# A change to a kernel

A Trainium2 kernel in raw Bass. Each change is traced through the code before it is run; then its result is given, and at the end why.

## The inputs

From the reference program:

~~~python
D_MODEL = 1024
BATCH = 1
SEQ = 256
DEPTH = 2
MEM_LEN = 256
N_BRANCHES = 4
MIX_WIDTH = D_MODEL // N_BRANCHES
HEAD_DIM = 64
MIX_HEADS = MIX_WIDTH // HEAD_DIM
NSA_CMP_LEN = 32
NSA_CMP_STRIDE = 16
NSA_SLC_LEN = 64
NSA_TOP_N = 8
NSA_WINDOW = 512
Q_BLOCK = 128
FORCE_BONUS = 1e4
N_BUCKETS = 32
MAX_DISTANCE = 128
RET_CHUNK = 128
ROPE_BASE = 10000.0
RET_NORM_EPS = 1e-5
RWKV_DECAY_LORA = 32
RWKV_AAA_LORA = 32
RWKV_GATE_LORA = 64
RWKV_GN_EPS = 64e-5
RWKV_SIZES = (MIX_WIDTH, MIX_WIDTH, MIX_WIDTH, RWKV_DECAY_LORA, RWKV_AAA_LORA, RWKV_GATE_LORA)
RWKV_COLS = sum(RWKV_SIZES)
CONV_WIDTH = 3
XA_HEADS = 4
XA_HEAD_DIM = D_MODEL // XA_HEADS
D_FF = 4 * D_MODEL
IN_SIZES = (MIX_WIDTH, 6 * HEAD_DIM, 3 * MIX_HEADS, 4 * MIX_WIDTH, RWKV_COLS, 3 * MIX_WIDTH, N_BRANCHES * D_MODEL)
IN_COLS = sum(IN_SIZES)
RMS_EPS = 1e-6
NEG_INF = -1e30
N_EVEN = (DEPTH + 1) // 2
N_ODD = DEPTH // 2
EPS = 1e-6
LRU_WIDTH = D_MODEL // 2
LRU_BLOCKS = 8
CONV_W = 4
LRU_C = 8.0
def setup_inputs(seed=0):
    out = dict(first_inputs(seed))
    for name, value in second_inputs(seed + 1).items():
        if name != "x":
            out[name + "_2"] = value
    return out
def setup_inputs(seed=0):
    import zlib
    import numpy as np
    out = dict(_drawn_inputs(seed))
    spreads = {}
    factors = {'nsa_cmp_pe': 5.785,
     'ret_norm_g': 5.321,
     'rwkv_w2': 3.366,
     'rwkv_a0': 2.883,
     'rwkv_k_k': 5.744,
     'rwkv_k_a': 4.569,
     'rwkv_ln_g': 5.78,
     'rwkv_ln_b': 6.197,
     'ln_xa_pre': 2.961,
     'ln_xa_post': 2.781,
     'ln_mlp_pre': 3.108,
     'ln_mlp_post': 3.304,
     'norm_mix_2': 6.098,
     'norm_ffn_2': 5.494,
     'norm_final_2': 8.184,
     'ev_conv_b_2': 6.596,
     'ev_ga_w_2': 3.684,
     'ev_ga_b_2': 27.174,
     'ev_gx_b_2': 8.0,
     'ev_f_b_2': 62.812,
     'od_gate_b_2': 8.0,
     'od_head_norm_2': 25.347}
    for name, (base, spread) in spreads.items():
        noise = np.random.default_rng([zlib.crc32(name.encode()), seed]).standard_normal(out[name].shape)
        drawn = base * np.exp(spread * noise) if base else spread * noise
        out[name] = jnp.asarray(drawn.astype(out[name].dtype))
    for name, factor in factors.items():
        out[name] = (out[name] * factor).astype(out[name].dtype)
    return out
~~~

## The kernel

This version passes the check below. Parts that the changes do not touch are left out, as marked.

~~~python
import math
from contextlib import ExitStack
import numpy as np
import concourse.bass as bass
from concourse import mybir
F32 = mybir.dt.float32
U32 = mybir.dt.uint32
I32 = mybir.dt.int32
ALU = mybir.AluOpType
ACT = mybir.ActivationFunctionType
AX = mybir.AxisListType.X
P = 128
D = 1024
T = 256
NT = T // P
KD = D // P
DEPTH = 2
HD = 64
# ... lines 19 to 41 left out
    half = NBUCKET // 2
# ... lines 43 to 53 left out
PARAM_AT = dict(zip(PARAMS, np.cumsum([0] + list(PARAMS.values())).tolist()))
# ... lines 55 to 61 left out
EVEN_SLABS = [(2560, 2568)] + slabs_of(2560)
ODD_SLABS = [(3072, 3088)] + slabs_of(3072)
# ... lines 64 to 88 left out
    o["ev_w_in_2"] = tiled(f["ev_w_in_2"][0], EVEN_SLABS)
    o["od_w_in_2"] = tiled(f["od_w_in_2"][0], ODD_SLABS)
# ... lines 91 to 177 left out
        self.sem = ctx.enter_context(nc.semaphore(name))
# ... lines 179 to 185 left out
def build(nc, a, out):
# ... lines 187 to 193 left out
    def sem(name):
        return count_of(name).sem
    def value(s, count):
        return count if loop.reg is None else loop.reg * s.per_round + count
    def up(name, by=1):
        s = count_of(name)
        s.posted += by
        if loop.reg is not None:
            loop.touched[(s, "")] = s.per_round
        return by
    def at(name):
        return value(count_of(name), count_of(name).posted)
# ... lines 206 to 229 left out
    with ctx:
        x = sb("x", [P, NT, D])
        hT = sb("hT", [P, KD, T])
        fbT = sb("fbT", [P, 8 * UNIT])
        bias = fbT[:, 0:2048].rearrange("p (t a c s) -> p t a c s", t=NT, a=2, c=2)
# ... lines 235 to 239 left out
        slabA = sb("slabA", [P, 2, 4096])
# ... lines 241 to 244 left out
        ps = ctx.enter_context(nc.psum_tensor("ps", [P, 8, 512], F32))
        stat = sb("stat", [P, 64])
        st2 = sb("st2", [P, 64])
        def U(n, units=1, off=0, size=None, parts=P):
            size = units * UNIT if size is None else size
            return work[0:parts, n * UNIT + off:n * UNIT + off + size]
# ... lines 251 to 258 left out
        def param(name, pattern, parts=P, **sizes):
# ... lines 260 to 270 left out
        fb = prm[0:8, PARAM_AT["fb"]:PARAM_AT["fb"] + 1]
# ... lines 272 to 279 left out
        load, key, by_size, rank_f = (fbT[:, 6688 + 8 * i:6696 + 8 * i] for i in range(4))
# ... lines 281 to 322 left out
        def halves_of(n, half=0):
# ... lines 324 to 405 left out
        class Ring:
# ... lines 407 to 410 left out
            def load(self, sp, parts, end=None):
                n, b = self.loaded, self.loaded % len(self.bufs)
                self.loaded += 1
                self.ends.append(end or (self.used, 1))
                if n >= len(self.bufs):
                    name, by = self.ends[n - len(self.bufs)]
                    sp.wait_ge(sem(name), due("sp", name, by))
                full = f"{self.name}_full{b}"
                for dst, src in parts:
                    sp.dma_start(dst(self.bufs[b]), src).then_inc(sem(full), up(full, 16))
            def take(self, pe, parts=1):
                b = self.taken % len(self.bufs)
                self.taken += 1
                full = f"{self.name}_full{b}"
                pe.wait_ge(sem(full), due("pe", full, 16 * parts))
                return self.bufs[b]
        ringA, ringB = (Ring(n, [buf[:, i, :] for i in range(2)]) for n, buf in (("slabA", slabA), ("slabB", slabB)))
        up_rings = (Ring("up_a", [slabA[:, 0, :], slabA[:, 1, :]], "up_a"), Ring("up_b", [fbT[:, 0:4096]], "up_b"))
        down_rings = (Ring("down_a", [slabB[:, 0, :], slabB[:, 1, :]], "down_a"), Ring("down_b", [fbT[:, 4096:6144]], "down_b"))
        def block_of(w, start, width, parts=P):
            return bass.AP(tensor=w.tensor, offset=w.offset + start, ap=[[width, parts], [1, width]])
        def cols(w, slabs, c0):
            n = dict(slabs)[c0] - c0
            return (lambda s: s[:, 0:KD * n]), block_of(w, start_of(slabs, c0), KD * n)
        def kview(slab, n):
            return slab[:, 0:KD * n].rearrange("p (k n) -> p k n", k=KD)
# ... lines 437 to 443 left out
        def _(sp):
            def linear(w, n, ends, first=0):
                for c0, end in zip(range(first, n, 512), ends):
                    ringA.load(sp, [cols(w, slabs_of(n), c0)], end)
            def groups(n):
                return "proj_ready", n
            def whole(s):
                return s
            def ffn_steps(steps, gated, w13, w2, last=None):
                for n in range(steps + 1):
                    if n < steps and gated:
                        ringA.load(sp, [(whole, w13[n])], ("hidden_psum", 2) if n < plain_steps(gated) else ("up_products", 4))
                    elif n < steps and n % 2 == 0:
                        ringA.load(sp, [(whole, w13[n // 2])], ("hidden_psum", 4) if n < plain_steps(gated) else ("up_products", 4))
                    if n:
                        ringB.load(sp, [(whole, w2[n - 1])], last if n == steps else None)
            for t in range(NT):
                sp.dma_start(x[:, t, :], a["x"][0, t * P:(t + 1) * P, :]).then_inc(sem(f"x_loaded{t}"), up(f"x_loaded{t}", 16))
                if t == 0:
                    sp.dma_start(cst[:, 0:C_RMASK], a["consts"][:, 0:C_RMASK]).then_inc(sem("ident_loaded"), up("ident_loaded", 16))
            sp.dma_start(prm[:, 0:GAIN_W], a["params"][:, 0:GAIN_W]).then_inc(sem("gains_loaded"), up("gains_loaded", 16))
            for l in range(DEPTH):
                w = a["w_in"][l]
                for c0, n in ((0, 4), (KS0, 3)):
                    ringA.load(sp, [cols(w, IN_SLABS, c0)], groups(n))
                ringA.load(sp, [(lambda s: s[:, 0:3 * CMP_STRIDE * HD], a["nsa_cmp_w"][l])], ("cmp_psum", 1))
                for c0, n in ((RET0, 2), (RET0 + 512, 2), (CONV0, 2), (CONV0 + 512, 1), (RWKV0, 4), (RWKV0 + 512, 3)):
                    ringA.load(sp, [cols(w, IN_SLABS, c0)], groups(n))
                for i, m in enumerate(SIDE):
                    for half in range(2):
                        ringA.load(sp, [cols(w, IN_SLABS, GATE0 + m * D + half * 512)], groups(4) if (i, half) == (3, 0) else None)
                        if half == 0:
                            ringB.load(sp, [(whole, a["w_branch"][l, m])], ("side_psum", KD))
                rows = (None, ("rows_psum", 2))
                linear(a["w_mix_out"][l], D, rows)
                of_last_gates = 2
                for c0, n in ((0, of_last_gates + 2), (512, 4)):
                    ringA.load(sp, [cols(a["xa_wkv"][l], slabs_of(2 * D), c0)], groups(n))
                linear(a["xa_wq"][l], D, 2 * [groups(4)])
                linear(a["xa_wkv"][l], 2 * D, 2 * [groups(4)], first=D)
# ... lines 484 to 495 stand in the diff
            def id_of(g, side):
                r = g // UPS + PAIRS * side
                if r not in of:
                    of[r] = sp.value_load(expert[:, r:r + 1], min_val=0, max_val=NEXP - 1)
                return of[r]
            def up_slab(g, side):
                if g < PAIRS * UPS:
                    up_rings[side].load(sp, [(whole, a["od_exp_w13"][bass.ds(id_of(g, side), 1), g % UPS, :, :].rearrange("e p n -> p (e n)"))])
            def down_slab(g, side):
                if g < PAIRS * UPS:
                    down_rings[side].load(sp, [(whole, a["od_exp_w2_2"][bass.ds(id_of(g, side), 1), g % UPS, :, :].rearrange("e p n -> p (e n)"))])
# ... lines 507 to 515 left out
            for t in (1, 0):
                sp.wait_ge(sem("result_rows"), due("sp", "result_rows"))
                sp.dma_start(out[0, t * P:(t + 1) * P, :], x[:, t, :]).then_inc(sem("result_out"), up("result_out", 16))
            sp.wait_ge(sem("result_out"), due("sp", "result_out", 32))
# ... lines 520 to 522 left out
        def _(pool):
            def row(ap1, parts):
                return bass.AP(tensor=ap1.tensor, offset=ap1.offset, ap=[[0, parts], [1, ap1.shape[0]]])
# ... lines 526 to 538 left out
            with nc.allow_non_contiguous_dma(reason="rows for every partition"):
# ... lines 540 to 543 left out
                pool.wait_ge(sem("slabA_full1"), 16)
                pool.dma_start(prm[:, GAIN_W:PARAM_W], a["params"][:, GAIN_W:PARAM_W]).then_inc(sem("params_loaded"), up("params_loaded", 16))
                pool.dma_start(fbT[:, 0:2048], a["bias"]).then_inc(sem("bias_table"), up("bias_table", 16))
# ... lines 547 to 562 left out
        def _(pe):
# ... lines 564 to 569 left out
            def group(pieces):
                g = proj["pe"]
                proj["pe"] += 1
                if proj["held"] == PROJ:
                    pe.wait_ge(sem("proj_free"), due("pe", "proj_free"))
                else:
                    proj["held"] += 1
# ... lines 577 to 582 stand in the diff
                proj["pe"] += 1
                if side.get("plain", 0):
                    side["plain"] -= 1
                    proj["held"] += 1
                    pe.wait_ge(sem("side_gate"), due("pe", "side_gate"))
                elif proj["held"] == PROJ:
                    pe.wait_ge(sem("proj_free"), due("pe", "proj_free"))
                else:
                    proj["held"] += 1
                return g % PROJ
            def seven(w, tokens, ws, ts_, turned=False):
# ... lines 594 to 599 left out
                for part in (factors[0:4], factors[4:7]):
                    g = next_bank()
                    for c, (lhs, rhs) in enumerate(part):
# ... lines 603 to 607 left out
                    last.then_inc(sem("proj_ready"), up("proj_ready"))
            def chT(slab, n, c0, width, dst=0):
                v = kview(slab, n)
                return (lambda k: v[:, k, c0:c0 + width]), (lambda k: hT[:, k, :]), width, dst, T
            def rowsof(slab, n, c0, width, t, dst=0, src=None):
                v, s = kview(slab, n), (hT if src is None else src)
                return (lambda k: s[:, k, t * P:(t + 1) * P]), (lambda k: v[:, k, c0:c0 + width]), P, dst, width
# ... lines 615 to 625 left out
            def split_groups(groups, then_T):
                first = proj["pe"]
                for g in range(first, first + len(groups)):
                    if proj["held"] == PROJ:
                        pe.wait_ge(sem("proj_free"), due("pe", "proj_free"))
                    else:
                        proj["held"] += 1
                proj["pe"] += len(groups)
                for t in range(NT):
                    if t:
                        norm_T(then_T, [t])
                    take_hT(1)
                    for g, pieces in enumerate(groups, first):
                        for p, (lhs, rhs, rows, c0, n) in enumerate(pieces):
                            for k in range(KD):
                                if g == first and p == 0 and k == KD // 2:
                                    take_hT(1)
                                last = mm(ps[0:rows, g % PROJ, c0 + t * P:c0 + (t + 1) * P], lhs(k), hT[:, k, t * P:(t + 1) * P], start=(k == 0), stop=(k == KD - 1))
                        if t:
                            last.then_inc(sem("proj_ready"), up("proj_ready"))
# ... lines 646 to 655 left out
            def nsa(l):
# ... lines 657 to 659 left out
                s = ringA.take(pe)
                split_groups([[chT(s, KS0, c0, P)] for c0 in (Q0, Q0 + P, KV0)], hrows)
# ... lines 662 to 665 left out
                s = ringA.take(pe)
                group([chT(s, n, 0, P)])
                group([chT(s, n, P, P)])
# ... lines 669 to 671 left out
                cw = ringA.take(pe)
# ... lines 673 to 682 left out
                vc = U(4, off=320, size=HD, parts=NCMP)
# ... lines 684 to 711 left out
            def next_inputs(i):
                if i % 2 == 0:
                    side["slab"] = ringA.take(pe)
# ... lines 715 to 717 left out
                elif i < 6:
                    group([chT(s, 512, 256 * (i % 2) + P * j, P, T * j) for j in range(2)])
                else:
                    group([chT(s, 256, P * j, P, T * j) for j in range(2)])
            def rwkv_inputs(i):
                if i % 4 == 0:
                    side["slab"] = ringA.take(pe)
                n = 512 if i < 4 else CONV0 - RWKV0 - 512
                group([chT(side["slab"], n, P * (i % 4), P)])
# ... lines 727 to 898 left out
                pe.wait_ge(sem("proj_free"), due("pe", "proj_free", proj["held"]))
# ... lines 900 to 906 left out
                    pe.wait_ge(sem("proj_free"), due("pe", "proj_free"))
# ... lines 908 to 961 left out
                        pe.wait_ge(sem("proj_free"), due("pe", "proj_free"))
                        pe.wait_ge(sem("side_gate"), due("pe", "side_gate", 2 * len(gate_pairs) + 2))
                rows_out(merged, column=merged_columns)
            def cross():
# ... lines 966 to 997 left out
                pe.wait_ge(sem("proj_free"), due("pe", "proj_free", proj["held"]))
# ... lines 999 to 1010 left out
                rows_out(xo, then_T=hrows, turned=columns_out)
            def ffn(steps, gated, edges):
                def hidden_of(i, s, tokens):
                    for j in range(2):
                        for w in range(1 + gated):
                            v = s[:, 2048 * w:2048 * (w + 1)].rearrange("p (k n) -> p k n", k=KD)
                            for k in range(KD):
                                if (i, j, w, k) == (0, 0, 0, KD // 2):
                                    take_hT(1)
                                last = mm(ps[:, plain_bank(i, j, gated), w * T + tokens.start:w * T + tokens.stop], v[:, k, j * P:(j + 1) * P], hT[:, k, tokens],
# ... lines 1021 to 1023 left out
                def up_products(i, w, s, part):
                    a = s[:, 2048 * w:2048 * (w + 1)].rearrange("p (h k n) -> p h k n", h=2, k=4)
                    b = hT.rearrange("p (h k) t -> p h k t", h=2)
# ... lines 1027 to 1035 left out
                    for c, (lhs, rhs) in enumerate(factors[4 * part:4 * part + 4]):
# ... lines 1037 to 1041 left out
                def down_products(i, w2, c0, c1):
                    he, hs, ws = hidden_of_step(i), hidden_sums(i), down_sums(i)
                    if c0 == 0:
                        pe.wait_ge(sem("sums_ready"), due("pe", "sums_ready", 2))
                    for b, lhs, rhs in ((4, he[:, 2, :], w2[:, 1, 0:512]), (5, hs[:, 3, :], w2[:, 1, 512:D]), (6, he[:, 3, :], ws[:, 3, :]), (7, hs[:, 0, :], ws[:, 0, :]),
                                        (2, hs[:, 1, :], ws[:, 1, :]), (3, hs[:, 2, :], ws[:, 2, :]), (1, he[:, 0, :], w2[:, 0, 0:512]))[c0:c1]:
# ... lines 1048 to 1059 left out
                def down_slab():
                    return ringB.take(pe).rearrange("p (j n) -> p j n", j=2)
                begun = plain_steps(gated)
                slabs_at = (ringA.taken, ringB.taken)
                taken = []
                def up_slab(i):
                    if gated or i % 2 == 0:
                        taken.append(ringA.take(pe))
                    return taken[-1] if gated else taken[i // 2][:, 2048 * (i % 2):2048 * (i % 2 + 1)]
                slabs = []
                for t in range(NT):
                    if t:
                        norm_T(hrows, [t])
# ... lines 1073 to 1114 left out
            def dense_pair():
                for n in range(2 * UPS + 1):
                    if n < 2 * UPS:
                        s = up_rings[n % 2].take(pe)
                        for j in range(2):
                            for w in range(2):
                                v = s[:, 2048 * w:2048 * (w + 1)].rearrange("p (k n) -> p k n", k=KD)
                                for k in range(KD):
                                    last = mm(ps[:, 2 * (n % 2) + j, w * T:(w + 1) * T], v[:, k, j * P:(j + 1) * P], hT[:, k, :], start=(k == 0), stop=(k == KD - 1))
# ... lines 1124 to 1147 left out
            hrows = U(14, 2).rearrange("p (n d) -> p n d", n=NT)
            for l in range(DEPTH):
                norm_T(hrows, [0])
                nsa(l)
                retention()
                rwkv(l)
                merge()
# ... lines 1155 to 1163 stand in the diff
            s = ringA.take(pe)
            for j in range(4):
                group([chT(s, 512, P * j, P)])
            gd = fbT[:, 0:1024].rearrange("p (w c n) -> p w c n", w=2, c=4)
            xc = U(13).rearrange("p (c t) -> p c t", c=4)
            pe.wait_ge(sem("lru_conv"), due("pe", "lru_conv"))
            pe.wait_ge(sem("lru_gate_loaded"), due("pe", "lru_gate_loaded", 16))
# ... lines 1171 to 1174 left out
            s = ringA.take(pe)
            for j in range(4):
                group([chT(s, 512, P * j, P)])
            s = ringA.take(pe)
# ... lines 1179 to 1207 left out
            def out_rows(t, half, ks):
                if half == len(slabs):
                    slabs.append(kview(ringA.take(pe), 512))
# ... lines 1211 to 1236 left out
            out_rows(1, 1, range(KD // 2))
            norm_T(hrows, [0])
            out_rows(1, 1, range(KD // 2, KD)).then_inc(sem("sum_psum"), up("sum_psum"))
            ffn(FF2 // STEP, True, "sum_psum")
            norm_T(hrows, [0])
            def rows_inputs(i):
# ... lines 1243 to 1252 stand in the diff
                    group([chT(s, 512, 256 * half + P * j, P, T * j) for j in range(2)])
                    if half == 0:
                        pe.wait_ge(sem("gla_inputs"), due("pe", "gla_inputs"))
                        for h in range(H):
                            last = mm(banks(4, 2)[:, h * T:(h + 1) * T], gw2[:, h * P:(h + 1) * P], lrT, start=True, stop=True)
                        last.then_inc(sem("gla_in_psum"), up("gla_in_psum"))
# ... lines 1259 to 1300 left out
            def gla_rows_out():
                slabs = []
                gla_turn(0)
                for t in range(NT):
                    gla_turned(t)
                    for half in range(2):
                        if half and not t:
                            gla_turn(1)
                        if not t:
                            slabs.append(kview(ringA.take(pe), 512))
                        for k in range(KD):
                            if t and half and k == KD // 2:
                                norm_T(hrows, [0])
# ... lines 1314 to 1318 left out
            def keep_busy(n):
                for _ in range(n):
# ... lines 1321 to 1326 left out
            def logits(t, half):
                take_hT(1)
                for k in range(4 * half, 4 * half + 4):
                    last = mm(ps[:, t, 0:NEXP], hT[:, k, t * P:(t + 1) * P], routw[:, k, :], start=(k == 0), stop=(k == KD - 1))
# ... lines 1331 to 1349 left out
            def up_a(g, part):
# ... lines 1351 to 1358 left out
                for c, (lhs, rhs) in enumerate(factors[4 * part:4 * part + 4]):
# ... lines 1360 to 1382 left out
            def down_a(g):
# ... lines 1384 to 1388 left out
                for c, (lhs, rhs) in enumerate(((he[:, 0, 0, :], w2[:, 0, 0]), (he[:, 0, 1, :], w2[:, 1, 0]), (hs[:, 3, :], w2[:, 1, 1]), (he[:, 1, 1, :], ws[:, 3]),
# ... lines 1390 to 1418 left out
            def turn_spread(parts):
                pe.wait_ge(sem("pick_gates"), due("pe", "pick_gates", len(parts) * NT))
# ... lines 1421 to 1515 left out
        def _(act):
            def A(o, i, f=ACT.Copy, **kw):
                nc.scalar.activation(o, i, f, **kw).then_inc(sem("act_order"), up("act_order"))
                act.wait_ge(sem("act_order"), at("act_order"))
            def take():
                act.wait_ge(sem("proj_ready"), due("act", "proj_ready"))
                b = proj["act"] % PROJ
                proj["act"] += 1
                return ps[:, b, :]
            def side_gates(n):
                for u in range(gated["act"], gated["act"] + n):
# ... lines 1527 to 1531 left out
                    nc.scalar.activation(half[:, T:2 * T], ps[:, side_bank(u), T:2 * T], ACT.Copy).then_inc(sem("side_gate"), up("side_gate"))
# ... lines 1533 to 1537 left out
            def paired_gates():
                while proj["act"] % PROJ != gate_pairs[0] % PROJ:
                    proj["act"] += 1
                for i, u in enumerate(gate_pairs):
                    for c in (slice(0, 4), slice(4, 7)):
                        nc.scalar.activation(gate_products(i)[:, c, :], take()[:, 0:(c.stop - c.start) * P].rearrange("p (c t) -> p c t", t=P), ACT.Copy).then_inc(sem("proj_free"), up("proj_free"))
                        act.wait_ge(sem("proj_free"), at("proj_free"))
# ... lines 1545 to 1549 left out
                    for j in range(2):
# ... lines 1551 to 1553 left out
                        nc.scalar.activation(half[:, T:2 * T], ps[:, b, j * T:(j + 1) * T], ACT.Copy).then_inc(sem(done), up(done))
# ... lines 1555 to 1563 left out
            def two_heads(dst, h, p, scale=1.0, done=True):
                A(dst[:, h, :], p[0:HD, 0:T], scale=scale)
                nc.scalar.activation(dst[:, h + 1, :], p[HD:P, 0:T], ACT.Copy, scale=scale).then_inc(sem("proj_free"), up("proj_free"))
                act.wait_ge(sem("proj_free"), at("proj_free"))
            def load_root():
                A(stat[:, 60:61], stat[:, 60:61], ACT.Sqrt)
            def mean_square(rows, m):
                A(U(12), rows, ACT.Square, accum_out=m)
                nc.scalar.activation(m, m, ACT.Sqrt, scale=1.0 / D, bias=eps).then_inc(sem("mean_square"), up("mean_square"))
# ... lines 1573 to 1593 left out
            def ffn_products(steps, gated):
# ... lines 1595 to 1600 left out
                for i in range(plain_steps(gated), steps):
                    for w in range(1 + gated):
                        p = products_in(i, w, gated)
                        for part, c in enumerate((slice(0, 4), slice(4, 7))):
                            act.wait_ge(sem("up_products"), due("act", "up_products"))
                            nc.scalar.activation(p[:, c, :], ps[:, up_bank(i, w, part, steps), 0:(c.stop - c.start) * P].rearrange("p (c t) -> p c t", t=P), ACT.Copy).then_inc(sem("products_out"), up("products_out"))
# ... lines 1607 to 1612 left out
                    if i == steps - 2:
                        act.wait_ge(sem("slabB_used"), accumulated)
                        nc.scalar.activation(U(12, size=512), ps[:, 1, :], ACT.Copy).then_inc(sem("products_out"), up("products_out"))
# ... lines 1616 to 1621 left out
            for l in range(DEPTH):
# ... lines 1623 to 1629 left out
                def columns(dst):
                    nc.scalar.activation(dst, take()[:, 0:T], ACT.Copy).then_inc(sem("proj_free"), up("proj_free"))
                    act.wait_ge(sem("proj_free"), at("proj_free"))
                for i in range(2):
                    columns(qT[:, i, :])
                two_heads(U(3, parts=HD, size=512).rearrange("p (b t) -> p b t", b=2), 0, take())
                nc.scalar.activation(stat[:, 60:61], stat[:, 60:61], ACT.Copy).then_inc(sem("cmp_inputs"), up("cmp_inputs"))
                act.wait_ge(sem("cmp_inputs"), at("cmp_inputs"))
                nc.scalar.activation(vr[:, :, 0:HD], take()[:, 0:2 * HD].rearrange("p (t c) -> p t c", t=NT), ACT.Copy).then_inc(sem("proj_free"), up("proj_free"))
                act.wait_ge(sem("proj_free"), at("proj_free"))
# ... lines 1640 to 1646 left out
                A(vr[:, :, HD:P], p[:, :, 0:HD])
                nc.scalar.activation(U(4, off=512, size=24).rearrange("p (t c) -> p t c", t=NT), p[:, :, HD:HD + 12], ACT.Sigmoid).then_inc(sem("proj_free"), up("proj_free"))
                act.wait_ge(sem("proj_free"), at("proj_free"))
                nc.scalar.activation(stat[:, 60:61], stat[:, 60:61], ACT.Copy).then_inc(sem("nsa_inputs"), up("nsa_inputs"))
                act.wait_ge(sem("nsa_inputs"), at("nsa_inputs"))
                qk, vg = (U(i).rearrange("p (t c) -> p t c", t=NT) for i in (6, 7))
                def next_inputs(i):
                    p, dst = take(), qk[:, i, :] if i < 2 else U(14 + (i - 4) // 2, off=512 * (i % 2), size=512)
                    if i in (2, 3):
                        A(vg[:, i - 2, 0:MW], p[:, 0:MW])
                        nc.scalar.activation(vg[:, i - 2, MW:2 * MW], p[:, MW:2 * MW], ACT.Silu).then_inc(sem("proj_free"), up("proj_free"))
                        act.wait_ge(sem("proj_free"), at("proj_free"))
                    else:
                        nc.scalar.activation(dst, p, ACT.Copy).then_inc(sem("proj_free"), up("proj_free"))
                        act.wait_ge(sem("proj_free"), at("proj_free"))
                for t in range(NT):
                    for kind, n in enumerate((NCMP, (t + 1) * P, (t + 1) * P)):
                        softmax(n)
                        next_inputs(3 * t + kind)
                nc.scalar.activation(stat[:, 60:61], stat[:, 60:61], ACT.Copy).then_inc(sem("ret_inputs"), up("ret_inputs"))
                act.wait_ge(sem("ret_inputs"), at("ret_inputs"))
                next_inputs(6)
                nc.scalar.activation(stat[:, 60:61], stat[:, 60:61], ACT.Copy).then_inc(sem("conv_inputs"), up("conv_inputs"))
                act.wait_ge(sem("conv_inputs"), at("conv_inputs"))
                act.wait_ge(sem("rwkv_z_cleared"), due("act", "rwkv_z_cleared"))
                for i in range(7):
# ... lines 1673 to 1675 left out
                    if i in (3, 6):
                        nc.scalar.activation(stat[:, 60:61], stat[:, 60:61], ACT.Copy).then_inc(sem("rwkv_inputs"), up("rwkv_inputs"))
# ... lines 1678 to 1680 left out
                A(lora[0:32], lora[0:32], ACT.Tanh)
# ... lines 1682 to 1684 left out
                for b, name, dst in ((4, "rwkv_w0", rw_w), (5, "rwkv_a0", rw_a)):
                    for hp in range(2):
                        done = "rwkv_sigmoids" if b == 5 and hp else "act_order"
                        nc.scalar.activation(dst[:, hp, :], ps[:, b, hp * T:(hp + 1) * T], ACT.Sigmoid, bias=vecs[name][:, l, hp:hp + 1]).then_inc(sem(done), up(done))
# ... lines 1689 to 1691 left out
                A(rw_before, rw_before, ACT.Exp)
                A(rw_factor, rw_factor, ACT.Exp)
                A(rw_up, rw_cs, ACT.Exp)
# ... lines 1695 to 1705 left out
                for i in range(2):
                    nc.scalar.activation(xk[:, 2 * i:2 * i + 2, :].rearrange("p c t -> p (c t)"), take(), ACT.Copy).then_inc(sem("proj_free"), up("proj_free"))
                    act.wait_ge(sem("proj_free"), at("proj_free"))
                for u in range(cross_units):
# ... lines 1710 to 1713 left out
                    for c in (slice(0, 4), slice(4, 7)):
                        if u > 1 and c.start == 0:
                            act.wait_ge(sem("unit_taken"), due("act", "unit_taken"))
                        nc.scalar.activation(unit_products(u)[:, c, :], take()[:, 0:(c.stop - c.start) * P].rearrange("p (c t) -> p c t", t=P), ACT.Copy).then_inc(sem("proj_free"), up("proj_free"))
                        act.wait_ge(sem("proj_free"), at("proj_free"))
                    units_out.append(count_of("proj_free").posted)
                act.wait_ge(sem("unit_taken"), due("act", "unit_taken", 2))
                for t in range(NT):
                    act.wait_ge(sem("cross_out_psum"), due("act", "cross_out_psum"))
                    nc.scalar.activation(xo[:, :, t * P:(t + 1) * P], banks(2 * t, 2).rearrange("p (c t) -> p c t", c=KD), ACT.Copy).then_inc(sem("cross_out"), up("cross_out"))
                    act.wait_ge(sem("cross_out"), at("cross_out"))
                after("rows_psum", True)
                ffn_products(FF1 // STEP, False)
                after("rows_psum", True)
# ... lines 1728 to 1739 stand in the diff
            nc.scalar.activation(stat[:, 60:61], stat[:, 60:61], ACT.Copy).then_inc(sem("even_inputs"), up("even_inputs"))
            act.wait_ge(sem("even_inputs"), at("even_inputs"))
            lam, lru = vec2["ev_lambda_2"], (U(4), U(5))
            A(stat[:, 32:36], lam[:, :], ACT.Abs)
            nc.scalar.activation(stat[:, 36:40], stat[:, 32:36], ACT.Exp, scale=-1.0).then_inc(sem("lru_exp"), up("lru_exp"))
            act.wait_ge(sem("lru_exp"), at("lru_exp"))
            for i in range(2):
                two_heads(fq[0:HD], 2 * i, take(), HD ** -0.5)
            act.wait_ge(sem("fox_exp_in"), due("act", "fox_exp_in"))
            A(U(2, off=768, size=256, parts=8), U(2, off=512, size=256, parts=8), ACT.Exp, scale=-1.0)
            nc.scalar.activation(U(2, off=768, size=256, parts=8), U(2, off=768, size=256, parts=8), ACT.Ln, bias=1.0).then_inc(sem("lru_exp"), up("lru_exp"))
# ... lines 1751 to 1754 left out
            for w, n in enumerate(("ev_ga_b_2", "ev_gx_b_2")):
                for c in range(4):
                    done = "lru_sigmoids" if w and c == 3 else "act_order"
                    nc.scalar.activation(lru[w][:, c * T:(c + 1) * T], banks(4 + 2 * w, 2)[:, c * T:(c + 1) * T], ACT.Sigmoid, bias=vec2[n][:, c:c + 1]).then_inc(sem(done), up(done))
# ... lines 1759 to 1761 left out
            A(U(6), U(4), ACT.Exp, scale=-1.0)
# ... lines 1763 to 1771 left out
            for t in range(NT):
                nc.scalar.activation(fv[:, t, :], take(), ACT.Copy).then_inc(sem("proj_free"), up("proj_free"))
                act.wait_ge(sem("proj_free"), at("proj_free"))
            nc.scalar.activation(stat[:, 60:61], stat[:, 60:61], ACT.Copy).then_inc(sem("even_inputs"), up("even_inputs"))
            act.wait_ge(sem("even_inputs"), at("even_inputs"))
            def fox_exp(g):
                act.wait_ge(sem("fox_max"), due("act", "fox_max"))
                for i in range(4):
                    done = "exp_out" if i == 3 else "act_order"
                    nc.scalar.activation(fox_S(g)[:, i, :], fox_S(g)[:, i, :], ACT.Exp, bias=fox_stat(g, 0)[:, i:i + 1], accum_out=fox_stat(g, 1)[:, i:i + 1]).then_inc(sem(done), up(done))
                    act.wait_ge(sem(done), at(done))
            def fox_turned(g):
                act.wait_ge(sem("fox_turned"), due("act", "fox_turned"))
                n = 512 * (g // 2 + 1)
                nc.scalar.activation(fox_PT(g), banks(6, 2)[:, 512 * (g == 1):512 * (g == 1) + n], ACT.Copy).then_inc(sem("fox_PT"), up("fox_PT"))
                act.wait_ge(sem("fox_PT"), at("fox_PT"))
            def fox_columns(t):
                act.wait_ge(sem("fox_out_psum"), due("act", "fox_out_psum"))
                nc.scalar.activation(merged[:, 4:8, t * P:(t + 1) * P], ps[:, 3, :].rearrange("p (c t) -> p c t", c=4), ACT.Copy).then_inc(sem("fox_out"), up("fox_out"))
# ... lines 1791 to 1795 left out
            fox_turned(1)
            fox_columns(0)
            fox_exp(3)
            fox_turned(2)
            fox_turned(3)
            fox_columns(1)
            after("sum_psum", False)
# ... lines 1803 to 1812 stand in the diff
            def rows_in(dst, i, f):
                half, t = i // 2, i % 2
                nc.scalar.activation(dst[:, t, 512 * half:512 * (half + 1)], take(), f).then_inc(sem("proj_free"), up("proj_free"))
                act.wait_ge(sem("proj_free"), at("proj_free"))
            def head_squares(n):
                act.wait_ge(sem("gla_out"), due("act", "gla_out"))
                for h in range(H):
                    A(U(12, size=T), banks(4 + 2 * n, 2)[:, h * T:(h + 1) * T], ACT.Square, accum_out=gla_mean[:, n, h:h + 1])
# ... lines 1821 to 1833 stand in the diff
            A(gla_up, gla_cs, ACT.Exp)
            nc.scalar.activation(gla_down, gla_cs, ACT.Exp, scale=-1.0).then_inc(sem("gla_ln"), up("gla_ln"))
            act.wait_ge(sem("gla_ln"), at("gla_ln"))
            for i in range(4):
                rows_in(gla_v, i, ACT.Copy)
            nc.scalar.activation(stat[:, 60:61], stat[:, 60:61], ACT.Copy).then_inc(sem("gla_v"), up("gla_v"))
            act.wait_ge(sem("gla_v"), at("gla_v"))
# ... lines 1841 to 1859 left out
            with act.If(fullest <= 8 * BIG):
# ... lines 1861 to 1866 left out
                for g in range(1, PAIRS * UPS):
                    act.wait_ge(sem("up_products"), due("act", "up_products"))
                    nc.scalar.activation(products_a[:, 0:4, :], ps[:, 0, 0:4 * P].rearrange("p (c n) -> p c n", n=P), ACT.Copy).then_inc(sem("products_out"), up("products_out"))
# ... lines 1870 to 1874 left out
                    nc.scalar.activation(products_a[:, 4:7, :], ps[:, 0, 0:3 * P].rearrange("p (c n) -> p c n", n=P), ACT.Copy).then_inc(sem("products_out"), up("products_out"))
# ... lines 1876 to 1887 left out
        def _(dve):
# ... lines 1889 to 1911 left out
            hrows = U(14, 2).rearrange("p (n d) -> p n d", n=NT)
# ... lines 1913 to 1920 left out
            def norm_columns(gain, dst, t):
                for half in range(2):
                    dve.wait_ge(sem("norm_T"), due("dve", "norm_T"))
                    p = ps[:, 4 + 2 * t + half, :].rearrange("p (k t) -> p k t", k=4)
                    d = dst[:, 4 * half:4 * half + 4, t * P:(t + 1) * P]
# ... lines 1926 to 1943 left out
            def next_norm(residual, gain):
                for t in range(NT):
                    residual(t)
                    norm_rows(x, hrows, t)
                    norm_columns(gain, hT, t)
# ... lines 1949 to 1990 left out
            def token_block_sums(dst, src):
                b = src.rearrange("p (h k) t -> p h k t", h=2)
                b11, b12, b21, b22 = b[:, 0, :, 0:P], b[:, 0, :, P:T], b[:, 1, :, 0:P], b[:, 1, :, P:T]
                sub(dst[:, 0], b12, b11)
                sub(dst[:, 1], b22, dst[:, 0])
                sub(dst[:, 2], b22, b12)
                sub(dst[:, 3], b21, dst[:, 1])
            def block_sums(dst, w):
# ... lines 1999 to 2003 left out
                v.tensor_tensor(dst[:, 3], a12, dst[:, 1], ALU.subtract).then_inc(sem("sums_ready"), up("sums_ready"))
# ... lines 2005 to 2128 left out
            for l in range(DEPTH):
# ... lines 2130 to 2151 left out
                v.tensor_copy(U(4, off=320, size=HD, parts=NCMP), ps[0:NCMP, 3, 64:64 + HD]).then_inc(sem("cmp_ready"), up("cmp_ready"))
# ... lines 2153 to 2278 left out
                def kept(dst, i, mask, done="dve_order"):
                    V(v.tensor_tensor(dst[0:CH, :, 0:CH], gram[0:CH, :, i, 0:CH], m128(mask)[0:CH, :, 0:CH], ALU.mult))
                    v.tensor_tensor(dst[:, :, CH:P], gram[:, :, i, CH:P], m128(mask)[:, :, CH:P], ALU.mult).then_inc(sem(done), up(done))
# ... lines 2282 to 2349 left out
                    dve.wait_ge(sem("proj_free"), units_out.pop(0))
# ... lines 2351 to 2367 left out
                    dve.wait_ge(sem("proj_free"), units_out.pop(0))
# ... lines 2369 to 2522 left out
            parts = gla_cs.rearrange("p h (n a t) -> p (h n) a t", n=NT, a=2)
# ... lines 2524 to 2575 left out
            def half_columns(gain, half):
                k = slice(4 * half, 4 * half + 4)
                dve.wait_ge(sem("norm_T"), due("dve", "norm_T"))
                v.tensor_tensor(hT[:, k, P:T], ps[:, 6 + half, :].rearrange("p (k t) -> p k t", k=4), gain[:, k].unsqueeze(2).broadcast_to([P, 4, P]), ALU.mult).then_inc(sem("hT_ready"), up("hT_ready"))
# ... lines 2580 to 2804 left out
            with dve.Else():
# ... lines 2806 to 2808 left out
                v.tensor_copy(U(4, off=64, size=T, parts=NEXP), ps[0:NEXP, 1, 0:T]).then_inc(sem("router_T"), up("router_T"))
# ... lines 2810 to 2833 left out
def kernel(**inputs):
# ... lines 2835 to 2842 left out
    for key, value in arrays.items():
        args[key[3:]] = nc.dram_tensor(key, value.shape, _mybir.dt.from_np(value.dtype), kind="ExternalInput").ap()
# ... lines 2845 to 2848 left out
~~~

## The check

Each version is built for the chip and then run in the instruction-level simulator with its race detector on. The run must end, and the outputs must be finite and agree with the reference within bounds. A version can fail by a data race, a semaphore race, a deadlock, NaN or inf, wrong values, a read of memory that it has not written, or a refusal by the build. The simulator fills memory that was never written with NaN and refuses most reads of bytes that still belong to an earlier tile. The race detector takes semaphore waits and drains, with what follows from them, as order. Queue order serves between TensorE's matmuls and transposes, except in the row-tile case below; on another engine it does not order a compute instruction's write after an earlier compute instruction's read, whatever the distance. It also counts as data races, when nothing orders them, two engines on one PSUM bank and 32-partition quadrant, reads included; two matmuls from different row tiles of one tiling mode into one bank and quadrant; and two Pool instructions in which different Q7 cores both read or both write the same 16 partitions, the cores being counted from each operand's start partition. A wait on an engine's compute instruction covers its earlier compute instructions. Most reads of SBUF or PSUM bytes last written under another tensor's name are refused, padding included.

## Change 1, to the kernel above

~~~diff
--- before.py
+++ after.py
@@ -484,12 +484,16 @@
                 linear(a["xa_wo"][l], D, rows)
                 ffn_steps(FF1 // STEP, False, a["mlp_w1"][l], a["mlp_w2"][l], ("rows_psum", 2))
             sums = (None, ("sum_psum", 2))
-            for (c0, _), n in zip(EVEN_SLABS, (1, 2, 2, 4, 4, 2)):
-                ringA.load(sp, [cols(a["ev_w_in_2"], EVEN_SLABS, c0)], groups(n))
+            for i, n in enumerate((2, 2, 4, 4, 2)):
+                ringA.load(sp, [cols(a["ev_w_in_2"], EVEN_SLABS, 512 * i)], groups(n))
+                if i == 1:
+                    ringB.load(sp, [cols(a["ev_w_in_2"], EVEN_SLABS, EVEN_SLABS[0][0])])
             linear(a["ev_w_out_2"][0], D, sums)
             ffn_steps(FF2 // STEP, True, a["ev_ffn_w13"], a["ev_ffn_w2_2"][0])
-            for (c0, _), n in zip(ODD_SLABS, (1, 2, 2, 2, 2, 2, 2)):
-                ringA.load(sp, [cols(a["od_w_in_2"], ODD_SLABS, c0)], groups(n))
+            for i in range(6):
+                ringA.load(sp, [cols(a["od_w_in_2"], ODD_SLABS, 512 * i)], groups(2))
+                if i == 1:
+                    ringB.load(sp, [cols(a["od_w_in_2"], ODD_SLABS, ODD_SLABS[0][0])])
             linear(a["od_w_out_2"][0], D, sums)
             sp.wait_ge(sem("experts_ranked"), due("sp", "experts_ranked"))
             of = {}
@@ -577,6 +581,12 @@
                 for lhs, rhs, rows, c0, n in pieces:
                     for k in range(KD):
                         last = mm(ps[0:rows, g % PROJ, c0:c0 + n], lhs(k), rhs(k), start=(k == 0), stop=(k == KD - 1))
+                last.then_inc(sem("proj_ready"), up("proj_ready"))
+            def few_columns(n):
+                v, b = kview(ringB.take(pe), n), next_bank()
+                for k in range(KD):
+                    for t in range(NT):
+                        last = mm(ps[HD * t:HD * t + n, b, 0:P], v[:, k, :], hT[:, k, t * P:(t + 1) * P], start=(k == 0), stop=(k == KD - 1))
                 last.then_inc(sem("proj_ready"), up("proj_ready"))
             def next_bank():
                 g = proj["pe"]
@@ -1155,9 +1165,9 @@
                 cross()
                 ffn(FF1 // STEP, False, "rows_psum")
             norm_T(hrows, [0])
-            s8, s = ringA.take(pe), ringA.take(pe)
-            split_groups([[chT(s8, 8, 0, 8)]]
-                         + [[chT(s, 512, 256 * half + P * j, P, T * j) for j in range(2)] for half in range(2)], hrows)
+            s = ringA.take(pe)
+            split_groups([[chT(s, 512, 256 * half + P * j, P, T * j) for j in range(2)] for half in range(2)], hrows)
+            few_columns(8)
             s = ringA.take(pe)
             for half in range(2):
                 group([chT(s, 512, 256 * half + P * j, P, T * j) for j in range(2)])
@@ -1243,10 +1253,10 @@
                 if i % 2 == 0:
                     side["slab"] = ringA.take(pe)
                 group([rowsof(side["slab"], 512, 0, 512, i % 2)])
-            s16, s = ringA.take(pe), ringA.take(pe)
+            s = ringA.take(pe)
             lrT = U(15, off=0, size=256, parts=16)
-            split_groups([[chT(s16, 16, 0, 16)]]
-                         + [[chT(s, 512, 256 * half + P * j, P, T * j) for j in range(2)] for half in range(2)], hrows)
+            split_groups([[chT(s, 512, 256 * half + P * j, P, T * j) for j in range(2)] for half in range(2)], hrows)
+            few_columns(16)
             for i in range(1, 2):
                 s = ringA.take(pe)
                 for half in range(2):
@@ -1728,12 +1738,18 @@
             xr = U(8, 2, size=4 * (T + 3)).rearrange("p (c t) -> p c t", c=4)
             yr = U(10).rearrange("p (c t) -> p c t", c=4)
             fv = fbT[:, 6144:7168].rearrange("p (n c) -> p n c", n=NT)
-            nc.scalar.activation(U(2, off=0, size=256, parts=8), take()[0:8, 0:T], ACT.Identity, bias=fb[:, 0:1]).then_inc(sem("proj_free"), up("proj_free"))
-            act.wait_ge(sem("proj_free"), at("proj_free"))
+            def both_tiles(dst, n):
+                p = take()
+                A(dst[:, 0:P], p[0:n, 0:P])
+                nc.scalar.activation(dst[:, P:T], p[HD:HD + n, 0:P], ACT.Copy).then_inc(sem("proj_free"), up("proj_free"))
+                act.wait_ge(sem("proj_free"), at("proj_free"))
             act.wait_ge(sem("lru_pad"), due("act", "lru_pad"))
             for i in range(2):
                 nc.scalar.activation(xr[:, 2 * i:2 * i + 2, 3:T + 3], take().rearrange("p (c t) -> p c t", c=2), ACT.Copy).then_inc(sem("proj_free"), up("proj_free"))
                 act.wait_ge(sem("proj_free"), at("proj_free"))
+            f_in = U(2, off=0, size=256, parts=8)
+            both_tiles(f_in, 8)
+            A(f_in, f_in, ACT.Identity, bias=fb[:, 0:1])
             for i in range(2):
                 nc.scalar.activation(yr[:, 2 * i:2 * i + 2, :].rearrange("p c t -> p (c t)"), take(), ACT.Copy).then_inc(sem("proj_free"), up("proj_free"))
                 act.wait_ge(sem("proj_free"), at("proj_free"))
@@ -1803,10 +1819,6 @@
             ffn_products(FF2 // STEP, True)
             after("sum_psum", False)
             q, k = gla_q, gla_k
-            nc.scalar.activation(U(15, off=0, size=256, parts=16), take()[0:16, 0:T], ACT.Copy).then_inc(sem("proj_free"), up("proj_free"))
-            act.wait_ge(sem("proj_free"), at("proj_free"))
-            nc.scalar.activation(stat[:, 60:61], stat[:, 60:61], ACT.Copy).then_inc(sem("gla_inputs"), up("gla_inputs"))
-            act.wait_ge(sem("gla_inputs"), at("gla_inputs"))
             def columns_in(dst, i, sc):
                 nc.scalar.activation(dst[:, 2 * i:2 * i + 2, :].rearrange("p c t -> p (c t)"), take(), ACT.Copy, scale=sc).then_inc(sem("proj_free"), up("proj_free"))
                 act.wait_ge(sem("proj_free"), at("proj_free"))
@@ -1821,13 +1833,16 @@
             def head_roots(n):
                 nc.scalar.activation(gla_mean[:, n, :], gla_mean[:, n, :], ACT.Sqrt, scale=1.0 / T, bias=eps).then_inc(sem("mean_square"), up("mean_square"))
                 act.wait_ge(sem("mean_square"), at("mean_square"))
-            columns_in(q, 0, P ** -0.5)
+            for i in range(2):
+                columns_in(q, i, P ** -0.5)
+            both_tiles(U(15, off=0, size=256, parts=16), 16)
+            nc.scalar.activation(stat[:, 60:61], stat[:, 60:61], ACT.Copy).then_inc(sem("gla_inputs"), up("gla_inputs"))
+            act.wait_ge(sem("gla_inputs"), at("gla_inputs"))
+            columns_in(k, 0, 1.0)
             act.wait_ge(sem("gla_exp_in"), due("act", "gla_exp_in"))
             A(U(6), U(5), ACT.Exp, scale=-1.0)
             nc.scalar.activation(U(6), U(6), ACT.Ln, bias=1.0).then_inc(sem("gla_ln"), up("gla_ln"))
             act.wait_ge(sem("gla_ln"), at("gla_ln"))
-            columns_in(q, 1, P ** -0.5)
-            columns_in(k, 0, 1.0)
             columns_in(k, 1, 1.0)
             act.wait_ge(sem("gla_exp_in"), due("act", "gla_exp_in"))
             A(gla_far, gla_far, ACT.Exp)
~~~

### Trace

1. The hunks in diff order.
- SP, even input: the slab loop becomes five ringA loads with ends `groups(2, 2, 4, 4, 2)`. After the second comes a ringB load of the 8-column slab, with no end given.
- SP, odd input: six ringA loads, each `groups(2)`, with a 16-column ringB load after the second.
- PE: a new `few_columns(n)` takes a ringB slab and a projection bank, writes partitions 0:n and 64:64+n, and posts `proj_ready`.
- PE, even: `s8` is dropped, `split_groups` has two groups, and `few_columns(8)` follows.
- PE, odd: the same with `few_columns(16)`.
- ACT, even: `both_tiles` is added. The forget-gate inputs move after the two `xr` copies and their bias is applied in place.
- ACT, odd: the `lrT` copy and the `gla_inputs` post move after both `q` copies. `columns_in(k, 0)` now precedes the `gla_exp_in` wait.

2. Are the `few_columns` matmuls legal? The stationary operand is `v[:, k, :]`, 128 x 8 or 128 x 16. The moving operand is `hT[:, k, t * P:(t + 1) * P]`, 128 x 128. The output is 8 or 16 partitions starting at 0 or 64, by 128 fp32 columns, inside one bank. Two accumulation groups are open at once, one per `t`. The Trainium skill's PSUM page says a `first_mm` clears bits only over the bank and the quadrants written. Partitions 0:16 lie in quadrant 0 and 64:80 in quadrant 2, so the starts at `k == 0` do not clear each other's bits. K is 128 for both, so the row tile is the same. These operands are sound.

3. Do PE and ACT still walk the banks in the same order? Even PE: two split groups, few, then two groups of the next slab. Even ACT: two `xr` takes, `both_tiles`, two `yr` takes. Odd PE: two split groups, few, two groups. Odd ACT: `q` 0, `q` 1, `both_tiles`, `k` 0, `k` 1. Both agree, and `both_tiles` posts `proj_free` once per bank. Its first read ends with `A`, which waits, before the posting read.

4. Are the new ACT operands sound? `both_tiles(f_in, 8)` writes `U(2, off=0, size=256, parts=8)`, columns 0:128 and 128:256. The second copy's completion is waited on through `proj_free`, then `A(f_in, f_in, ACT.Identity, ...)` reads both halves. The `even_inputs` post comes after it, as before. PSUM partitions 64:72 were written by the `t = 1` matmuls. Nothing unwritten is read here.

5. Can the moved `gla_inputs` make a cycle? PE issues the two split groups, then few, then in the `i = 1` slab group half 0, and then waits `gla_inputs`. ACT posts it after three takes, all of them already issued by PE. ACT then takes `k` 0, which PE issued before its wait, and waits `gla_exp_in`. PE passes its wait meanwhile. The DVE side is left out, but nothing printed closes a cycle here.

6. Who releases the ringA slabs now? `groups(n)` returns `"proj_ready", n`. At load n the ring does `name, by = self.ends[n - len(self.bufs)]` and `sp.wait_ge(sem(name), due("sp", name, by))`. The body of `due` is left out, but its uses (one per ACT take, 16 per slab part) show a running total per engine and name. SP's total must therefore match every PE post on `proj_ready`. The constant `of_last_gates = 2`, added to one slab's count for posts made by an earlier stage, shows the same bookkeeping.

7. Count the even stage from a base B where SP's total and PE's posts agree. Before the change the ends were 1, 2, 2, 4, 4, 2, sum 15. The posts were 1 + 2 from the split, then 2, 4, 4, 2, also 15. Now the ends are 2, 2, 4, 4, 2, sum 14. The posts are 2 (split), 1 (`few_columns`), 2, 4, 4, 2, still 15. One post has no counterpart.

8. Run the loads, naming the ringA slabs a0 to a4.
- a2 goes to a0's buffer after a wait for B+2. Posts B+1 and B+2 are the split's two groups, made at `t = 1`. a0 is finished then, so this load is ordered.
- a3 goes to a1's buffer and waits B+4. Post B+3 is `few_columns`. Post B+4 is a1's group for `half` 0. Post B+5 is a1's group for `half` 1.
So SP may issue the DMA of a3 while the `half` 1 matmuls still read columns 256 to 511 of a1: two pieces, eight `k` each.

9. Does anything else hold that DMA back? Between the a2 and a3 loads SP has only the added `ringB.load` before a2, which waits on an older slabB end. The PE wait that follows concerns loads already made. A wait on B+4 covers PE instructions up to that post, and the `half` 1 matmuls come after it. The DMA writes the first 4096 columns of a1's buffer, `s[:, 0:KD * n]` with n = 512, which is all of it. The write and the reads are unordered on every schedule.

10. Do later slabs catch up? a4 into a2's buffer waits B+8, whereas a2's four groups are B+6 to B+9. Its last group is again unprotected. The shortage stays one, and the odd stage adds another: ends of 12 against 13 posts.

11. Who releases the ringB slab? Its end defaults to `(self.used, 1)`, and `few_columns` posts only `proj_ready`. Load E+2 (the second w2 slab of the even FFN) then waits for one `slabB_used` more than has a matching post. The posting lines are left out, but the FFN's last step in each layer is given `("rows_psum", 2)`, which suggests that it posts no `slabB_used`. In that case the odd ringB load, which waits on step S-2, would need a post that never comes, and SP would stand still. That is a possible hang, but it lies at or after the even FFN.

12. Weighing: the certain and earliest fault is the a3 DMA write into a1's buffer beside the `half` 1 matmul reads, since the added `proj_ready` post satisfies SP's count one group early. The starved `slabB_used` count comes later and rests on unseen lines. Wrong values would only follow from the same early overwrite. The forecast is a data race on slabA in SBUF during the even input projections.

Verdict before the run: it fails with a data race (chance of passing: 4 in 100).

### Result

The version failed with a data race.

~~~text
RaceCondition: Single-core race (core 0)
WRITE(slabA) without proper synchronization with prior op READ(slabA) which is PE instruction #4219, but this WRITE is only synchronized with PE instructions through #4218. The current op is SDMA packets on HWDGE queue of SP (qSPDynamicHW) engines 0,1,2,3,4,5,6,7,8,9,10,11,12,13,14,15 (#118 on engine 0).
Prior Instruction I-6893 :  PE Matmult wait:S[proj_free]>=106 out=[dt.float32@ps_set+1024:[[4096, 128], [1, 256]]] in=[dt.float32@hT_set:[[2048, 128], [1, 256]], dt.float32@slabA_set+4352:[[8192, 128], [1, 128]]] start_tensor_calc=True stop_tensor_calc=False tile_size=(128, 128) tile_position=(0, 0) 
Current Instruction I-281 :  SP DMACopy wait:S[proj_ready]>=102 out=[dt.float32@slabA_set+4096:[[8192, 128], [1, 4096]]] in=[dt.float32@in_ev_w_in_2_set+1581056:[[4096, 128], [1, 4096]]] queue=qSPDynamicHW mode=Copy oob_is_err=True cce_op=AluOpType.bypass single_packet=False ant_dge_precooked=True  update:S[slabA_full1]+=16
~~~

## Trying a fix

Steps 7 to 9 found it: I-281 waits `proj_ready` 102, covering PE through #4218; #4219, I-6893, starts `half` 1 at slabA_set+4352. The second slab's end must count `few_columns`, in both stages. Step 11's default ringB end needs no new post: `groups(0)`.

~~~diff
--- before.py
+++ after.py
@@ -485,14 +485,14 @@
                 ffn_steps(FF1 // STEP, False, a["mlp_w1"][l], a["mlp_w2"][l], ("rows_psum", 2))
             sums = (None, ("sum_psum", 2))
-            for i, n in enumerate((2, 2, 4, 4, 2)):
+            for i, n in enumerate((2, 3, 4, 4, 2)):
                 ringA.load(sp, [cols(a["ev_w_in_2"], EVEN_SLABS, 512 * i)], groups(n))
                 if i == 1:
-                    ringB.load(sp, [cols(a["ev_w_in_2"], EVEN_SLABS, EVEN_SLABS[0][0])])
+                    ringB.load(sp, [cols(a["ev_w_in_2"], EVEN_SLABS, EVEN_SLABS[0][0])], groups(0))
             linear(a["ev_w_out_2"][0], D, sums)
             ffn_steps(FF2 // STEP, True, a["ev_ffn_w13"], a["ev_ffn_w2_2"][0])
             for i in range(6):
-                ringA.load(sp, [cols(a["od_w_in_2"], ODD_SLABS, 512 * i)], groups(2))
+                ringA.load(sp, [cols(a["od_w_in_2"], ODD_SLABS, 512 * i)], groups(3 if i == 1 else 2))
                 if i == 1:
-                    ringB.load(sp, [cols(a["od_w_in_2"], ODD_SLABS, ODD_SLABS[0][0])])
+                    ringB.load(sp, [cols(a["od_w_in_2"], ODD_SLABS, ODD_SLABS[0][0])], groups(0))
             linear(a["od_w_out_2"][0], D, sums)
             sp.wait_ge(sem("experts_ranked"), due("sp", "experts_ranked"))
~~~

The even waits become B+2, B+5, B+9, B+13 and B+15, each the last post of its slab; the odd sum is 13 again. When the second w2 slab loads, SP's `proj_ready` total already includes `few_columns`, so `groups(0)` orders the overwrite. Risks are how the unseen `due` treats zero, the shifted buffer parity in unseen FFN lines, and the second-to-last w2 slab's `slabB_used` post that the odd load needs. A pass is likely. Chance of passing: 83 in 100.

The patched version passed the check.

The pass confirms the recount: each slab's release names its last group. The patch cures the race and gives up no part of the change. Two things rest on the left-out body of `due` and the left-out `slabB_used` posts: that `groups(0)` repeats the count already reached, and that the default end was wrong. No printed `ringB.load` follows the odd one, so its `groups(0)` is likely never used. The patched version was not run on a chip.

## Why change 1 failed

The deciding rule comes from the ring's code and the message: a buffer's release count must include every post up to its last reader, and a wait covers only instructions up to the post that meets it. Before the change the leading end of 1 counted the small slab's group. A chip is exposed too: the DMA page of the Trainium skill gives a DMA's ordering through semaphores, so weights could be overwritten under the matmuls.

The trace in hindsight. The forecast of a data race was right. Steps 7 and 8 decided it and hold. The wording of step 9 slips: the ringB load is issued before the a2 load, and nothing stands between the a2 and a3 loads. Step 6 rested on the left-out body of `due`; the printed wait bears out a running count. Step 11 guessed at left-out `slabB_used` posts, so its hang stays open: no run kept the default end past the race. The patched version avoids the question in the even stage, since `groups(0)` asks for no further post, and the release waits of a1 and a4, made before the second w2 slab's load, already cover `few_columns`. The odd-stage shortage of step 10 was not run alone either.

To carry over. When a slab moves to another ring but its consumer still posts the old ring's release semaphore, recount posts against every later release threshold, and give the new ring's slab a release whose count is sure to be reached, and only after its consumer's last read.
